# A change to a kernel

A Trainium2 kernel in Tile for eight cores. Each change is traced through the code before it is run; then its result is given, and at the end why.

## The inputs

From the reference program:

~~~python
D_MODEL = 1024
BATCH = 1
SEQ = 512
DEPTH = 2
GRID_W = 64
CTX_LEN = 256
HEAD_DIM = 64
ATTN_DIM = D_MODEL // 2
N_Q_HEADS = ATTN_DIM // HEAD_DIM
N_KV_HEADS = N_Q_HEADS // 4
Q_PER_KV = N_Q_HEADS // N_KV_HEADS
KV_DIM = N_KV_HEADS * HEAD_DIM
GMLP_DIM = D_MODEL - ATTN_DIM
GMLP_GROUP_DIM = 128
N_GMLP_GROUPS = GMLP_DIM // GMLP_GROUP_DIM
CHUNK = 128
MIX_DIM = ATTN_DIM + GMLP_DIM
IN_DIM = ATTN_DIM + 2 * KV_DIM + 2 * GMLP_DIM
FF_DIM = 4 * D_MODEL
Q_BLOCK = 128
ROPE_THETA = 10000.0
EPS = 1e-6
N_MOD = 6
kernel_name = "hybrid_gmlp_gqa_prefix_dit"
_drawn_inputs = setup_float32
def setup_float32(seed: int = 0) -> dict:
    key = jax.random.key(0)
    ks = jax.random.split(key, 17)
    f32 = jnp.float32
    nrm = lambda k, shape, s: (jax.random.normal(k, shape, f32) * s)
    gain = lambda k, shape: 1.0 + 0.02 * jax.random.normal(k, shape, f32)
    return {
        "x": nrm(ks[0], (BATCH, SEQ, D_MODEL), 1.0),
        "c": nrm(ks[1], (BATCH, D_MODEL), 1.0),
        "ctx": nrm(ks[2], (BATCH, CTX_LEN, D_MODEL), 1.0),
        "c_ctx": nrm(ks[3], (D_MODEL,), 1.0),
        "w_mod": nrm(ks[4], (DEPTH, D_MODEL, N_MOD * D_MODEL), D_MODEL ** -0.5),
        "b_mod": nrm(ks[5], (DEPTH, N_MOD * D_MODEL), 0.02),
        "norm1_g": gain(ks[6], (DEPTH, D_MODEL)),
        "w_in": nrm(ks[7], (DEPTH, D_MODEL, IN_DIM), D_MODEL ** -0.5),
        "q_norm_g": gain(ks[8], (DEPTH, HEAD_DIM)),
        "k_norm_g": gain(ks[9], (DEPTH, HEAD_DIM)),
        "gmlp_norm_g": gain(ks[10], (DEPTH, GMLP_DIM)),
        "w_spatial": nrm(ks[11], (DEPTH, N_GMLP_GROUPS, CHUNK, CHUNK), CHUNK ** -0.5),
        "b_spatial": gain(ks[12], (DEPTH, N_GMLP_GROUPS, CHUNK)),
        "w_out": nrm(ks[13], (DEPTH, MIX_DIM, D_MODEL), MIX_DIM ** -0.5),
        "norm2_g": gain(ks[14], (DEPTH, D_MODEL)),
        "w_ff1": nrm(ks[15], (DEPTH, D_MODEL, FF_DIM), D_MODEL ** -0.5),
        "w_ff2": nrm(ks[16], (DEPTH, FF_DIM, D_MODEL), FF_DIM ** -0.5),
    }
def setup_float32(seed=0):
    import zlib
    import numpy as np
    out = dict(_drawn_inputs(seed))
    spreads = {}
    factors = {'ctx': 3.367,
     'norm1_g': 4.145,
     'q_norm_g': 8.0,
     'k_norm_g': 8.0,
     'gmlp_norm_g': 7.095,
     'b_spatial': 7.271,
     'norm2_g': 2.863}
    for name, (base, spread) in spreads.items():
        noise = np.random.default_rng([zlib.crc32(name.encode()), seed]).standard_normal(out[name].shape)
        drawn = base * np.exp(spread * noise) if base else spread * noise
        out[name] = __import__('jax').numpy.asarray(drawn.astype(out[name].dtype))
    for name, factor in factors.items():
        out[name] = (out[name] * factor).astype(out[name].dtype)
    return out
def setup_inputs():
    return {k: jnp.asarray(v).astype(jnp.bfloat16) for k, v in setup_float32(0).items()}
~~~

## The kernel

This version passes the check below. Lines that stand in the diff are not repeated here, as marked.

~~~python
import numpy as np
import concourse.bass as bass
from concourse import mybir
BF = mybir.dt.bfloat16
F32 = mybir.dt.float32
ACTF = mybir.ActivationFunctionType
ALU = mybir.AluOpType
AX = mybir.AxisListType
ALL = ("core_a", "core_b", "hbm")
GROUPS = [list(range(8))]
EPS = 1e-6
def input_shard_spec():
    return {
        "c": (None, ALL),
        "c_ctx": (ALL,),
        "w_mod": (None, ALL, None),
        "w_ff1": (None, None, ALL),
        "w_ff2": (None, ALL, None),
        "w_spatial": (None, ("core_a", "core_b"), None, None),
        "b_spatial": (None, ("core_a", "core_b"), None),
        "gmlp_norm_g": (None, ("core_a", "core_b")),
    }
def rope_table():
    t = np.arange(512)
    inv = 10000.0 ** (-np.arange(16, dtype=np.float32) / 16)
    pos = np.stack([t // 64, t % 64], axis=1).astype(np.float32)
    ang = pos[:, :, None] * inv[None, None, :]
    cos, sin = np.cos(ang), np.sin(ang)
    c = np.stack([cos, cos], axis=2).reshape(512, 64)
    s = np.stack([-sin, sin], axis=2).reshape(512, 64)
# ... lines 31 to 42 stand in the diff
    def ct(name, shape, dt=F32):
        return cp.tile(shape, dt, name=name)
    def wt(tag, shape, dt=F32):
        return wp.tile(shape, dt, name=tag, tag=tag)
    def p1(shape, dt=F32):
# ... lines 48 to 108 stand in the diff
        part(640 + jk * 64, 64, w[:, :, 320:384])
        part(jg * 128, 128, w[:, :, 0:128])
# ... lines 111 to 127 stand in the diff
        S.dma_start(out=tab[:, g, 1], in_=ctab[bass.ds(2 * g + 1 - hs, 1)].rearrange("o p t d -> (o p) t d"))
    gq = ct("gq", [128, 2, 64], BF)
    gk = ct("gk", [128, 2, 64], BF)
    S.dma_start(out=gq[:], in_=ins["q_norm_g"][:, :].unsqueeze(0).broadcast_to([128, 2, 64]))
    S.dma_start(out=gk[:], in_=ins["k_norm_g"][:, :].unsqueeze(0).broadcast_to([128, 2, 64]))
    wsp = ct("wsp", [128, 2, 128], BF)
    S.dma_start(out=wsp[:], in_=ins["w_spatial"][:, :, :, :].rearrange("l o p q -> p (l o) q"))
    bsp = ct("bsp", [128, 2, 128], BF)
# ... lines 136 to 218 stand in the diff
            ss = p1([128, 32])
# ... lines 220 to 274 stand in the diff
            MS = ct(f"MS{l}", [128, 8, 2 if last else 3, 2, 16], BF)
            cidx = {2: 0, 0: 2, 1: 4}
            for g in order:
                Hg = H[0][g][:].rearrange("p r (k t) -> p r k t", k=8)
# ... lines 279 to 360 stand in the diff
                    for lo in range(0, nk * 128, 512):
                        hi = min(lo + 512, nk * 128)
                        T.matmul(ps[:, lo:hi], qT[r, g, :], kT[r, lo // 128:hi // 128, :].rearrange("p c t -> p (c t)"), start=True, stop=True)
                    mx = wt("mx", [128, 1])
# ... lines 365 to 383 stand in the diff
            rx = RX[l][:].rearrange("p (j h) (g t i) -> p j t g h i", h=2, t=2, i=16)
            py = p2([128, 8, 128])
# ... lines 386 to 394 stand in the diff
                V.tensor_tensor(t[:], py[:, :, g * 32:(g + 1) * 32], bk(m[:, 2, :, y]), ALU.mult)
                V.tensor_tensor(X[g][:], X[g][:], t[:], ALU.add)
                norm_send(l, 1, g, 1)
            for g in gs:
# ... lines 399 to 413 stand in the diff
                    for ni in range(2):
                        n = np_ * 2 + ni
                        for k in range(4):
                            T.matmul(pf[:, ni, :], wf2[l][:, k, n * 128:(n + 1) * 128], h1[:, k, :], start=(k == 0), stop=(k == 3))
                    o = FS[:, :, np_ * 2:np_ * 2 + 2, :]
                    i = pf[:].rearrange("p n (s t) -> p s n t", s=8)
                    if np_ % 2:
# ... lines 421 to 434 stand in the diff
                    px = p1([128, 2, 128], BF)
                    for k in range(8):
                        q = k // 2
# ... lines 438 to 445 stand in the diff
~~~

## The check

Each version is built for the chip and then run in the instruction-level simulator with its race detector on. The run must end, and the outputs must be finite and agree with the reference within bounds. A version can fail by a data race, a semaphore race, a deadlock, NaN or inf, wrong values, a read of memory that it has not written, or a refusal by the build. The simulator fills memory that was never written with NaN and refuses most reads of bytes that still belong to an earlier tile. Tile gives a tile its slot at its first write; tiles of one tag take their slots in the order in which the code first writes them, while other ready work may be reordered; a deadlock over slots is found when the kernel is built.

## Change 1, to the kernel above

~~~diff
--- before.py
+++ after.py
@@ -31,12 +31,8 @@
     return np.stack([c, s], axis=1).reshape(4, 128, 2, 64).astype(np.float32)
 def kernel(tc, ins, outs):
     nc = tc.nc
-    V, S, G, T, SY = nc.vector, nc.scalar, nc.gpsimd, nc.tensor, nc.sync
-    const = tc.sbuf_pool(name="const", bufs=1)
-    work = tc.sbuf_pool(name="work", bufs=2)
-    psA = tc.psum_pool(name="psA", bufs=2)
-    psB = tc.psum_pool(name="psB", bufs=4)
-    with const as cp, work as wp, psA as pa, psB as pb:
+    with tc.sbuf_pool(name="const", bufs=1) as cp, tc.sbuf_pool(name="work", bufs=2) as wp, \
+            tc.psum_pool(name="psA", bufs=2) as pa, tc.psum_pool(name="psB", bufs=4) as pb:
         body(tc, nc, ins, outs, cp, wp, pa, pb)
 def body(tc, nc, ins, outs, cp, wp, pa, pb):
     V, S, G, T, SY = nc.vector, nc.scalar, nc.gpsimd, nc.tensor, nc.sync
@@ -48,61 +44,41 @@
         return pb.tile(shape, dt, name="p1", tag="p1")
     def p2(shape, dt=F32):
         return pa.tile(shape, dt, name="p2", tag="p2")
-    I32 = mybir.dt.int32
-    def after(a, *bs):
-        for b_ in bs:
+    def gate(dma, ev):
+        if ev is not None:
             tc.add_manual_dep(
-                a.ins, b_.ins.name,
-                mybir.DependencyInfo(mybir.DependencyClass.NoSync, mybir.DependencyReason.DATA),
-                reason="activation table order")
-    def lnexp_table(*prev):
-        ld = S.preload_act_table_set("natural_log_exp_and_others")
-        after(ld, *prev)
-        return ld
-    def rsqrt_dve(x, shape):
-        y = wt("rq_y", shape)
-        a = wt("rq_a", shape)
-        V.tensor_scalar(y[:].bitcast(I32), x.bitcast(I32), 1, None, ALU.logical_shift_right)
-        V.tensor_scalar(y[:].bitcast(I32), y[:].bitcast(I32), -1.0, float(0x5F1FFFF9), ALU.mult, ALU.add)
-        for c0, c1 in ((-0.703952253, 1.68191391), (-0.5, 1.5), (-0.5, 1.5)):
-            V.scalar_tensor_tensor(a[:], y[:], c0, y[:], ALU.mult, ALU.mult)
-            V.tensor_tensor(a[:], a[:], x, ALU.mult)
-            V.scalar_tensor_tensor(y[:], a[:], c1, y[:], ALU.add, ALU.mult)
-        return y
-    pid_s = nc.sync.partition_id()
-    pid_a = nc.scalar.partition_id()
-    pid_v = nc.vector.partition_id()
-    jg = pid_s // 2
-    jk = pid_s // 4
-    hs = pid_a % 2
-    hv = (pid_v % 2) * 16
-    hw = 16 - hv
+                dma.ins, ev.ins.name,
+                mybir.DependencyInfo(mybir.DependencyClass.Sync, mybir.DependencyReason.DATA),
+                reason="load window")
+    S.preload_act_table_set("natural_log_exp_and_others")
     ctab = nc.inline_tensor(rope_table(), name="rope_tab")
-    ident_d = nc.inline_tensor(np.eye(128, dtype=np.float32), name="ident_tab")
     cc_f = ct("cc_f", [128, 2], BF)
     S.dma_start(out=cc_f[:, 0:1], in_=ins["c"][:, :].rearrange("o p -> p o"))
     S.dma_start(out=cc_f[:, 1:2], in_=ins["c_ctx"][:].unsqueeze(1))
     wmod = [cp.tile([128, 6144], BF, name="wmod0", tag="wmod")]
     SY.dma_start(out=wmod[0][:, 0:2048], in_=ins["w_mod"][0, :, 0:2048])
-    x_tok = ct("x_tok", [96, 1024], BF)
-    xv = ins["x"][:, :, :].rearrange("o (c s i) d -> (o s) c i d", c=4, s=8, i=16)
-    cv = ins["ctx"][:, :, :].rearrange("o (c s i) d -> (o s) c i d", c=2, s=8, i=16)
-    for c in range(4):
-        S.dma_start(out=x_tok[c * 16:(c + 1) * 16, :], in_=xv[bass.ds(pid_a, 1), c].rearrange("o i d -> (o i) d"))
-    for c in range(2):
-        S.dma_start(out=x_tok[64 + c * 16:64 + (c + 1) * 16, :], in_=cv[bass.ds(pid_a, 1), c].rearrange("o i d -> (o i) d"))
-    SY.dma_start(out=wmod[0][:, 2048:6144], in_=ins["w_mod"][0, :, 2048:6144])
     vec = ct("vec", [128, 128], BF)
     S.dma_start(out=vec[0:96, :], in_=ins["b_mod"][:, :].rearrange("l (a p) -> (l a) p", p=128))
     S.dma_start(out=vec[96:112, :], in_=ins["norm1_g"][:, :].rearrange("l (a p) -> (l a) p", p=128))
     S.dma_start(out=vec[112:128, :], in_=ins["norm2_g"][:, :].rearrange("l (a p) -> (l a) p", p=128))
-    ident = ct("ident", [128, 128], BF)
-    G.dma_start(out=ident[:], in_=ident_d[:, :])
+    pid_s = nc.sync.partition_id()
+    x_tok = ct("x_tok", [96, 1024], BF)
+    xv = ins["x"][:, :, :].rearrange("o (c s i) d -> (o s) c i d", c=4, s=8, i=16)
+    cv = ins["ctx"][:, :, :].rearrange("o (c s i) d -> (o s) c i d", c=2, s=8, i=16)
+    for c in range(2):
+        SY.dma_start(out=x_tok[64 + c * 16:64 + (c + 1) * 16, :], in_=cv[bass.ds(pid_s, 1), c].rearrange("o i d -> (o i) d"))
+    for c in range(4):
+        SY.dma_start(out=x_tok[c * 16:(c + 1) * 16, :], in_=xv[bass.ds(pid_s, 1), c].rearrange("o i d -> (o i) d"))
+    jg = pid_s // 2
+    jk = pid_s // 4
+    pid_v = nc.vector.partition_id()
+    hv = (pid_v % 2) * 16
+    hw = 16 - hv
     win, win_u, wout, wf1, wf2 = [], [], [], [], []
     wi = ins["w_in"]
-    def load_in(l):
+    def load_in(l, ev=None):
         def part(col, n, dst):
-            SY.dma_start(out=dst, in_=wi[l].rearrange("(k p) n -> p k n", p=128)[:, :, bass.ds(col, n)])
+            gate(SY.dma_start(out=dst, in_=wi[l].rearrange("(k p) n -> p k n", p=128)[:, :, bass.ds(col, n)]), ev)
         w = ct(f"win{l}", [128, 8, 384], BF)
         u = ct(f"wu{l}", [128, 8, 128], BF)
         part(512 + jk * 64, 64, w[:, :, 256:320])
@@ -111,17 +87,27 @@
         part(1280 + jg * 128, 128, w[:, :, 128:256])
         part(768 + jg * 128, 128, u[:])
         win.append(w); win_u.append(u)
-    def load_out(l):
+    def load_out(l, ev=None):
         w = cp.tile([128, 8, 1024], BF, name=f"wout{l}", tag="wout")
-        SY.dma_start(out=w[:], in_=ins["w_out"][l].rearrange("(k p) n -> p k n", p=128))
+        src = ins["w_out"][l].rearrange("(k p) n -> p k n", p=128)
+        for h in range(2):
+            gate(SY.dma_start(out=w[:, 4 * h:4 * h + 4], in_=src[:, 4 * h:4 * h + 4]), ev)
         wout.append(w)
-    def load_ff(l):
+    def load_f1(l, ev=None):
         a = ct(f"wf1_{l}", [128, 8, 512], BF)
-        SY.dma_start(out=a[:], in_=ins["w_ff1"][l].rearrange("(k p) n -> p k n", p=128))
+        gate(SY.dma_start(out=a[:], in_=ins["w_ff1"][l].rearrange("(k p) n -> p k n", p=128)), ev)
+        wf1.append(a)
+    def load_f2(l, ev=None):
         c = ct(f"wf2_{l}", [128, 4, 1024], BF)
-        SY.dma_start(out=c[:], in_=ins["w_ff2"][l].rearrange("(k p) n -> p k n", p=128))
-        wf1.append(a); wf2.append(c)
+        gate(SY.dma_start(out=c[:], in_=ins["w_ff2"][l].rearrange("(k p) n -> p k n", p=128)), ev)
+        wf2.append(c)
+    def load_mod1(ev):
+        w = cp.tile([128, 6144], BF, name="wmod1", tag="wmod")
+        gate(SY.dma_start(out=w[:], in_=ins["w_mod"][1]), ev)
+        wmod.append(w)
     load_in(0)
+    pid_a = nc.scalar.partition_id()
+    hs = pid_a % 2
     tab = ct("tab", [128, 2, 2, 2, 64])
     for g in range(2):
         S.dma_start(out=tab[:, g, 0], in_=ctab[bass.ds(hs + 2 * g, 1)].rearrange("o p t d -> (o p) t d"))
@@ -136,83 +122,74 @@
     S.dma_start(out=bsp[:], in_=ins["b_spatial"][:, :, :].rearrange("l o p -> o l p").broadcast_to([128, 2, 128]))
     gng_r = ct("gng_r", [2, 128], BF)
     S.dma_start(out=gng_r[:], in_=ins["gmlp_norm_g"][:, :])
-    load_out(0)
-    load_ff(0)
-    load_in(1)
-    load_ff(1)
+    ident = ct("ident", [128, 128], BF)
+    G.memset(ident[:], 1.0)
+    G.affine_select(out=ident[:], in_=ident[:], compare_op=ALU.is_equal, fill=0.0, base=0,
+                    pattern=[[-1, 128]], channel_multiplier=1)
     ones = ct("ones", [128, 128], BF)
     V.memset(ones[:], 1.0 / 1024)
-    RM = [ct(f"RM{l}", [128, 8, 96]) for l in range(2)]
+    RM = [ct("RM0a", [128, 8, 32]), ct("RM0b", [128, 8, 64]), ct("RM1", [128, 8, 96])]
     H = [[ct(f"H{b}_{g}", [128, 8, 256], BF) for g in range(3)] for b in range(2)]
     RX = [ct(f"RX{l}", [128, 8, 96 if l == 0 else 64], BF) for l in range(2)]
-    RF = [[ct(f"RF_{g}", [128, 8, 256], BF) for g in range(3)]] * 2
-    RO = [ct(f"RO{g}", [128, 8, 256], BF) for g in range(2)]
-    shared = [t[:] for t in RM + H[0] + H[1] + RX + RF[0] + RO]
-    nsem = 40
-    with tc.collective(replica_groups=GROUPS, shared_outs=shared, sems=nsem) as cc:
+    RF = [ct(f"RF_{g}", [128, 8, 256], BF) for g in range(3)]
+    shared = [t[:] for t in RM + H[0] + H[1] + RX + RF]
+    with tc.collective(replica_groups=GROUPS, shared_outs=shared, sems=32) as cc:
         sems = iter(cc.sems)
-        def ag(dst, src, pat="R p f -> S p R f"):
+        def send(dst, src, **kw):
             s = next(sems)
-            inc = cc.remote_dma_broadcast_einops(dst, src, remote_sem=s, repeat=pat)
+            inc = cc.remote_dma_broadcast_einops(dst, src, remote_sem=s, **kw)
             cc.wait_inc(s, inc, acquire=[dst])
-        def a2a(dst, src, pat="R p S f -> S p R f"):
-            s = next(sems)
-            inc = cc.remote_dma_broadcast_einops(dst, src, remote_sem=s, rearrange=pat)
-            cc.wait_inc(s, inc, acquire=[dst])
-        tabs = [lnexp_table()]
-        lnexps, gelus = [], []
+        def ag(dst, src):
+            send(dst, src, repeat="R p f -> S p R f")
+        def a2a(dst, src):
+            send(dst, src, rearrange="R p S f -> S p R f")
         cf = ct("cf", [128, 2])
         th = ct("th", [128, 2])
         V.tensor_copy(cf[:], cc_f[:])
         V.tensor_scalar(th[:], cf[:], -1.0, 80.0, ALU.mult, ALU.min)
-        a = S.activation(th[:], th[:], ACTF.Exp)
-        after(a, tabs[-1])
-        lnexps.append(a)
+        S.activation(th[:], th[:], ACTF.Exp)
         V.tensor_scalar(th[:], th[:], 1.0, None, ALU.add)
         V.reciprocal(th[:], th[:])
         V.tensor_tensor(cf[:], cf[:], th[:], ALU.mult)
         sc = ct("sc", [128, 4], BF)
         V.tensor_copy(sc[:, 0:2], cf[:])
         V.tensor_tensor(sc[:, 2:4], cf[:], sc[:, 0:2], ALU.subtract)
-        pv = p1([128, 128], BF)
-        T.transpose(pv[:], vec[:], ident[:])
         vecT = ct("vecT", [128, 128])
-        V.tensor_copy(vecT[:], pv[:])
-        pg = p1([128, 2], BF)
-        T.transpose(pg[:], gng_r[:], ident[0:2, 0:2])
         gng = ct("gng", [128, 2])
-        V.tensor_copy(gng[:], pg[:])
-        M = []
-        def mod_send(l):
-            ps = p1([128, 48, 4])
-            for f in range(48):
-                T.matmul(ps[:, f, :], wmod[l][:, f * 128:(f + 1) * 128], sc[:], start=True, stop=True)
-            mp = ct(f"mp{l}", [128, 96])
+        M = [ct(f"M{l}", [128, 6, 8, 2]) for l in range(2)]
+        A = [ct(f"A{l}", [128, 2, 8, 2]) for l in range(2)]
+        def mod_send(l, f0, f1, rm):
+            n = f1 - f0
+            ps = p1([128, n, 4])
+            for f in range(f0, f1):
+                T.matmul(ps[:, f - f0, :], wmod[l][:, f * 128:(f + 1) * 128], sc[:], start=True, stop=True)
+            mp = ct(f"mp{l}_{f0}", [128, 2 * n])
             V.tensor_reduce(mp[:].rearrange("p (f y) -> p f y", y=2), ps[:].rearrange("p f (x y) -> p f y x", x=2), AX.X, ALU.add)
-            ag(RM[l][:], mp[:])
-        def mod_recv(l):
-            m = ct(f"M{l}", [128, 6, 8, 2])
-            mf = m[:].rearrange("p a k y -> p (a k y)")
-            V.tensor_reduce(mf, RM[l][:].rearrange("p r f -> p f r"), AX.X, ALU.add)
-            m2 = m[:].rearrange("p a k y -> p (a k) y")
-            V.tensor_tensor(m2, m2, vecT[:, l * 48:(l + 1) * 48].unsqueeze(2).broadcast_to([128, 48, 2]), ALU.add)
-            A = ct(f"A{l}", [128, 2, 8, 2])
-            for n in range(2):
+            ag(rm[:], mp[:])
+        def mod_recv(l, f0, f1, rm, norms):
+            m = M[l]
+            mf = m[:].rearrange("p a k y -> p (a k y)")[:, 2 * f0:2 * f1]
+            V.tensor_reduce(mf, rm[:].rearrange("p r f -> p f r"), AX.X, ALU.add)
+            m2 = m[:].rearrange("p a k y -> p (a k) y")[:, f0:f1]
+            V.tensor_tensor(m2, m2, vecT[:, l * 48 + f0:l * 48 + f1].unsqueeze(2).broadcast_to([128, f1 - f0, 2]), ALU.add)
+            for n in norms:
                 gcol = vecT[:, 96 + n * 16 + l * 8:96 + n * 16 + l * 8 + 8]
-                V.tensor_scalar(A[:, n], m[:, 1 + 3 * n], 1.0, None, ALU.add)
-                V.tensor_tensor(A[:, n], A[:, n], gcol.unsqueeze(2).broadcast_to([128, 8, 2]), ALU.mult)
-            M.append((m, A))
-        mod_send(0)
-        wmod.append(cp.tile([128, 6144], BF, name="wmod1", tag="wmod"))
-        SY.dma_start(out=wmod[1][:], in_=ins["w_mod"][1])
+                V.scalar_tensor_tensor(A[l][:, n], m[:, 1 + 3 * n], 1.0, gcol.unsqueeze(2).broadcast_to([128, 8, 2]), ALU.add, ALU.mult)
+        mod_send(0, 0, 16, RM[0])
         X = [ct(f"X{g}", [128, 8, 32]) for g in range(3)]
         px = p1([128, 8, 96], BF)
         for k in range(8):
             T.transpose(px[:, k, :], x_tok[:, k * 128:(k + 1) * 128], ident[0:96, 0:96])
-        for g in range(3):
+        for g in (2, 0, 1):
             V.tensor_copy(X[g][:], px[:, :, g * 32:(g + 1) * 32])
+        pv = p1([128, 128], BF)
+        T.transpose(pv[:], vec[:], ident[:])
+        V.tensor_copy(vecT[:], pv[:])
         def bk(a):
             return a.unsqueeze(2).broadcast_to([128, 8, 32])
+        def ln_exp(dst, src, scale):
+            S.activation(dst, src, ACTF.Ln, bias=EPS, scale=scale)
+            S.activation(dst, dst, ACTF.Exp, scale=-0.5)
         def rstd_of(g):
             sq = wt("sq", [128, 8, 32], BF)
             S.activation(sq[:], X[g][:], ACTF.Square)
@@ -220,55 +197,54 @@
             for k in range(8):
                 T.matmul(ss[:], ones[:], sq[:, k, :], start=(k == 0), stop=(k == 7))
             rs = wt("rs", [128, 32])
-            a = S.activation(rs[:], ss[:], ACTF.Ln, bias=EPS)
-            after(a, tabs[-1])
-            b_ = S.activation(rs[:], rs[:], ACTF.Exp, scale=-0.5)
-            after(b_, tabs[-1])
-            lnexps.append(b_)
+            ln_exp(rs[:], ss[:], 1.0)
             return rs
-        def norm_send(l, n, g, hb):
-            m, A = M[l]
+        def norm_send(l, n, g, hb, rs=None):
             y = 1 if g == 2 else 0
-            rs = rstd_of(g)
+            rs = rs or rstd_of(g)
             t = wt("nt", [128, 8, 32])
-            V.tensor_tensor(t[:], X[g][:], bk(A[:, n, :, y]), ALU.mult)
+            V.tensor_tensor(t[:], X[g][:], bk(A[l][:, n, :, y]), ALU.mult)
             V.tensor_tensor(t[:], t[:], rs[:].unsqueeze(1).broadcast_to([128, 8, 32]), ALU.mult)
             hs_ = wt("hsend", [128, 8, 32], BF)
-            V.tensor_tensor(hs_[:], t[:], bk(m[:, 3 * n, :, y]), ALU.add)
+            V.tensor_tensor(hs_[:], t[:], bk(M[l][:, 3 * n, :, y]), ALU.add)
             ag(H[hb][g][:], hs_[:].rearrange("p k t -> p (k t)"))
         TC, TS = [], []
-        def swp(ap):
-            return ap.rearrange("p (a b f) -> p a b f", a=2, b=2)
-        for l in range(2):
+        def tables(l):
             tcl = ct(f"TC{l}", [128, 3, 4, 64])
             tsl = ct(f"TS{l}", [128, 2, 4, 64])
-            gqs = ct(f"gqs{l}", [128, 64])
-            G.tensor_scalar(gqs[:], gq[:, l], 0.125, None, ALU.mult)
-            for e in range(4):
-                gsrc = gqs[:] if e < 2 else gk[:, l]
-                G.tensor_copy(tcl[:, 2, e], gsrc)
-                for g in range(2):
-                    tb = tab[:, g, max(e - 2, 0)]
-                    G.tensor_tensor(tcl[:, g, e], tb[:, 0], gsrc, ALU.mult)
-                    o, s_, gg = swp(tsl[:, g, e]), swp(tb[:, 1]), swp(gsrc)
-                    for b in range(2):
-                        G.tensor_tensor(o[:, :, b], s_[:, :, b], gg[:, :, 1 - b], ALU.mult)
+            gs = wt("gains", [128, 2, 64])
+            gw = wt("gains_sw", [128, 2, 64])
+            V.tensor_scalar(gs[:, 0], gq[:, l], 0.125, None, ALU.mult)
+            V.tensor_copy(gs[:, 1], gk[:, l])
+            a, b = (t[:].rearrange("p e (a b f) -> p (e a) b f", a=2, b=2) for t in (gs, gw))
+            for h in range(2):
+                V.tensor_copy(b[:, :, h], a[:, :, 1 - h])
+            for e in range(2):
+                V.tensor_copy(tcl[:, 2, 2 * e:2 * e + 2], gs[:, e].unsqueeze(1).broadcast_to([128, 2, 64]))
+                for dst, gg, t in ((tcl, gs, 0), (tsl, gw, 1)):
+                    src = tab[:, :, :, t] if e else tab[:, :, 0, t].unsqueeze(2).broadcast_to([128, 2, 2, 64])
+                    V.tensor_tensor(dst[:, 0:2, 2 * e:2 * e + 2], src,
+                                    gg[:, e].unsqueeze(1).unsqueeze(1).broadcast_to([128, 2, 2, 64]), ALU.mult)
             TC.append(tcl); TS.append(tsl)
         wsT = ct("wsT", [128, 2, 128], BF)
-        for l in range(2):
-            pw = p1([128, 128], BF)
-            T.transpose(pw[:], wsp[:, l, :], ident[:])
-            V.tensor_copy(wsT[:, l, :], pw[:])
-        mod_recv(0)
+        mod_recv(0, 0, 16, RM[0], [0])
+        win_ev = []
         for l in range(2):
             last = l == 1
-            m, A = M[l]
+            m = M[l]
             order = [2, 0, 1]
             qgroups = [0, 1] if last else [2, 0, 1]
-            for g in order:
-                norm_send(l, 0, g, 0)
             if l == 0:
-                mod_send(1)
+                for g in order:
+                    norm_send(0, 0, g, 0)
+                tables(0)
+                for ll in range(2):
+                    pw = p1([128, 128], BF)
+                    T.transpose(pw[:], wsp[:, ll, :], ident[:])
+                    V.tensor_copy(wsT[:, ll, :], pw[:])
+                pg = p1([128, 2], BF)
+                T.transpose(pg[:], gng_r[:], ident[0:2, 0:2])
+                V.tensor_copy(gng[:], pg[:])
             kT = ct(f"kT{l}", [128, 6, 128], BF)
             Vt = ct(f"V{l}", [128, 6, 64], BF)
             qT = ct(f"qT{l}", [128, 3, 128], BF)
@@ -279,82 +255,85 @@
                 hasq = g in qgroups
                 HP = wt("HP", [128, 2, 8, 128], BF)
                 for e, off in ((0, hv), (1, hw)):
-                    V.tensor_copy(HP[:, e].rearrange("p k (r t) -> p r k t", r=8), Hg[:, :, :, bass.ds(off, 16)])
-                pz = [p1([128, 384]) for _ in range(2)]
+                    ev = V.tensor_copy(HP[:, e].rearrange("p k (r t) -> p r k t", r=8), Hg[:, :, :, bass.ds(off, 16)])
+                if l == 0 and g == order[-1]:
+                    gate(SY.dma_start(out=wmod[0][:, 2048:6144], in_=ins["w_mod"][0, :, 2048:6144]), ev)
+                    load_out(0); load_f1(0); load_f2(0)
+                pz = p2([128, 2, 512])
+                pkv = pz[:, 0, 0:256].rearrange("p (e c) -> p e c", e=2)
+                pq, pgu = pz[:, 1, 0:128], pz[:, 1, 128:384]
                 for e in range(2):
-                    lo = 0 if hasq and e == 0 else 256
                     for k in range(8):
-                        T.matmul(pz[e][:, lo:], HP[:, e, k, :], win[l][:, k, lo:], start=(k == 0), stop=(k == 7))
+                        T.matmul(pkv[:, e, :], HP[:, e, k, :], win[l][:, k, 256:384], start=(k == 0), stop=(k == 7))
+                    if hasq and e == 0:
+                        for k in range(8):
+                            T.matmul(pz[:, 1, 0:256], HP[:, 0, k, :], win[l][:, k, 0:256], start=(k == 0), stop=(k == 7))
+                if hasq:
+                    for k in range(8):
+                        T.matmul(pz[:, 1, 256:384], win_u[l][:, k, :], HP[:, 0, k, :], start=(k == 0), stop=(k == 7))
+                q0 = 0 if hasq else 2
                 z = wt("z", [128, 4, 64])
-                for e in range(2):
-                    S.copy(z[:, 2 + e, :], pz[e][:, 256:320])
-                    V.tensor_copy(Vt[:, cidx[g] + e, :], pz[e][:, 320:384])
+                rs = wt("rsk", [128, 4])
+                junk = wt("junk", [128, 64], BF)
+                S.copy(z[:, 2:4, :], pkv[:, :, 0:64])
                 if hasq:
-                    S.copy(z[:, 0:2, :], pz[0][:, 0:128].rearrange("p (h d) -> p h d", h=2))
-                    pu = p1([128, 128])
-                    for k in range(8):
-                        T.matmul(pu[:], win_u[l][:, k, :], HP[:, 0, k, :], start=(k == 0), stop=(k == 7))
-                q0 = 0 if hasq else 2
-                nq = 4 - q0
-                sq = wt("sqk", [128, 4, 64])
-                S.activation(sq[:, q0:], z[:, q0:], ACTF.Square)
-                rs = wt("rsk", [128, 4])
-                V.tensor_reduce(rs[:, q0:], sq[:, q0:], AX.X, ALU.add)
-                V.tensor_scalar(rs[:, q0:], rs[:, q0:], 1.0 / 64, EPS, ALU.mult, ALU.add)
-                if q0:
-                    V.memset(rs[:, 0:q0], 1.0)
-                rs = rsqrt_dve(rs[:], [128, 4])
+                    S.copy(z[:, 0:2, :], pq.rearrange("p (h d) -> p h d", h=2))
+                for e in range(q0, 4):
+                    src = pkv[:, e - 2, 0:64] if e >= 2 else pq[:, e * 64:(e + 1) * 64]
+                    S.activation(junk[:], src, ACTF.Square, accum_out=rs[:, e:e + 1])
+                ln_exp(rs[:, q0:], rs[:, q0:], 1.0 / 64)
+                S.copy(Vt[:, cidx[g]:cidx[g] + 2, :], pkv[:, :, 64:128])
                 t1 = wt("t1", [128, 4, 64])
                 V.tensor_tensor(t1[:, q0:], z[:, q0:], TC[l][:, g, q0:], ALU.mult)
                 if g != 2:
-                    t2 = wt("sqk", [128, 4, 64])
+                    t2 = wt("t2", [128, 4, 64])
                     zz = z[:, q0:].rearrange("p e (a b f) -> p (e a) b f", a=2, b=2)
                     to = t2[:, q0:].rearrange("p e (a b f) -> p (e a) b f", a=2, b=2)
                     tt = TS[l][:, g, q0:].rearrange("p e (a b f) -> p (e a) b f", a=2, b=2)
                     for b in range(2):
-                        V.tensor_tensor(to[:, :, b], zz[:, :, 1 - b], tt[:, :, b], ALU.mult)
+                        G.tensor_tensor(to[:, :, b], zz[:, :, 1 - b], tt[:, :, b], ALU.mult)
                     V.tensor_tensor(t1[:, q0:], t1[:, q0:], t2[:, q0:], ALU.add)
                 qk = wt("qk", [128, 6, 64], BF)
-                if hasq:
-                    V.tensor_tensor(qk[:, 0:2], t1[:, 0:2], rs[:, 0:2].unsqueeze(2).broadcast_to([128, 2, 64]), ALU.mult)
                 V.tensor_tensor(
                     qk[:, 2:6].rearrange("p (e u) d -> p e u d", u=2),
                     t1[:, 2:4].unsqueeze(2).broadcast_to([128, 2, 2, 64]),
                     rs[:, 2:4].unsqueeze(2).unsqueeze(3).broadcast_to([128, 2, 2, 64]), ALU.mult)
+                if hasq:
+                    V.tensor_tensor(qk[:, 0:2], t1[:, 0:2], rs[:, 0:2].unsqueeze(2).broadcast_to([128, 2, 64]), ALU.mult)
                 pt = p1([128, 3, 128], BF)
                 for e in range(0 if hasq else 1, 3):
                     T.transpose(pt[:, e, :], qk[:, 2 * e:2 * e + 2, :].rearrange("p e d -> p (e d)"), ident[:])
+                V.tensor_copy(kT[:, cidx[g]:cidx[g] + 2, :], pt[:, 1:3, :])
                 if hasq:
                     V.tensor_copy(qT[:, g, :], pt[:, 0, :])
-                V.tensor_copy(kT[:, cidx[g]:cidx[g] + 2, :], pt[:, 1:3, :])
                 if hasq:
-                    gg = wt("gg", [128, 128])
-                    ga = S.activation(gg[:], pz[0][:, 128:256], ACTF.Gelu_apprx_tanh)
-                    uT = wt("uT", [128, 128])
-                    gb = S.activation(uT[:], pu[:], ACTF.Gelu_apprx_tanh)
-                    after(ga, *lnexps)
-                    after(gb, *lnexps)
-                    gelus += [ga, gb]
+                    sg = wt("sg", [128, 256])
+                    S.activation(sg[:], pgu, ACTF.Square)
+                    V.scalar_tensor_tensor(sg[:], sg[:], 1.0 / 0.044715, pgu, ALU.add, ALU.mult)
+                    S.activation(sg[:], sg[:], ACTF.Exp, scale=-2.0 * 0.7978845608028654 * 0.044715)
+                    gu = wt("gu", [128, 2, 128])
+                    V.tensor_scalar(sg[:], sg[:], 1e30, 1.0, ALU.min, ALU.add)
+                    V.reciprocal(sg[:], sg[:])
+                    V.tensor_tensor(gu[:].rearrange("p a f -> p (a f)"), sg[:], pgu, ALU.mult)
                     st = wt("st", [128, 6])
-                    V.bn_stats(st[:], gg[:])
+                    V.bn_stats(st[:], gu[:, 0])
                     mv = wt("mv", [128, 2])
                     V.bn_aggr(mv[:], st[:])
-                    V.tensor_scalar(mv[:, 1:2], mv[:, 1:2], EPS, None, ALU.add)
-                    ry = rsqrt_dve(mv[:, 1:2], [128, 1])
+                    ln_exp(mv[:, 1:2], mv[:, 1:2], 1.0)
                     gn = wt("gn", [128, 128], BF)
-                    V.tensor_scalar(gn[:], gg[:], mv[:, 0:1], ry[:], ALU.subtract, ALU.mult)
+                    G.tensor_scalar(gn[:], gu[:, 0], mv[:, 0:1], mv[:, 1:2], ALU.subtract, ALU.mult)
                     pm = p1([128, 128])
                     T.matmul(pm[:], gn[:], wsT[:, l, :], start=True, stop=True)
                     tm = wt("tm", [128, 128])
                     V.scalar_tensor_tensor(tm[:], pm[:], gng[:, l:l + 1], bsp[:, l, :], ALU.mult, ALU.add)
-                    V.tensor_tensor(MS[:, :, g, 1, :], tm[:].rearrange("p (s i) -> p s i", s=8), uT[:].rearrange("p (s i) -> p s i", s=8), ALU.mult)
+                    G.tensor_tensor(MS[:, :, g, 1, :], tm[:].rearrange("p (s i) -> p s i", s=8), gu[:, 1].rearrange("p (s i) -> p s i", s=8), ALU.mult)
             if l == 0:
-                mod_recv(1)
-            tabs.append(lnexp_table(*gelus))
-            gelus.clear(); lnexps.clear()
+                mod_send(0, 16, 48, RM[1])
+                mod_recv(0, 16, 48, RM[1], [1])
+                tables(1)
             for g in qgroups:
                 nk = 2 if g == 2 else 6
-                po = [p1([128, 128]) for _ in range(2)]
+                o = wt("o", [128, 2, 64], BF)
                 for hd in range(2):
                     r = slice(hd * 64, hd * 64 + 64)
                     ps = p2([128, 1024])
@@ -365,19 +344,20 @@
                     V.tensor_reduce(mx[:], ps[:, 0:nk * 128], AX.X, ALU.max, negate=True)
                     P = wt("P", [128, 6, 128], BF)
                     sm = wt("sm", [128, 1])
-                    ex = S.activation(P[:, 0:nk].rearrange("p c t -> p (c t)"), ps[:, 0:nk * 128], ACTF.Exp, bias=mx[:], accum_out=sm[:])
-                    after(ex, tabs[-1])
-                    lnexps.append(ex)
+                    S.activation(P[:, 0:nk].rearrange("p c t -> p (c t)"), ps[:, 0:nk * 128], ACTF.Exp, bias=mx[:], accum_out=sm[:])
                     V.reciprocal(sm[:], sm[:])
-                    V.tensor_scalar(P[:, 0:nk], P[:, 0:nk], sm[:], None, ALU.mult)
                     ptp = p1([128, 6, 128], BF)
                     for c in range(nk):
                         T.transpose(ptp[:, c, :], P[:, c, :], ident[:])
                     PT = wt("PT", [128, 6, 128], BF)
                     V.tensor_copy(PT[:, 0:nk], ptp[:, 0:nk])
+                    po = p1([128, 64])
                     for c in range(nk):
-                        T.matmul(po[hd][r, :], Vt[:, c, :], PT[:, c, :], start=(c == 0), stop=(c == nk - 1))
-                    S.copy(MS[r, :, g, 0, :], po[hd][r, :].rearrange("p (s i) -> p s i", s=8))
+                        T.matmul(po[:], PT[:, c, :], Vt[:, c, :], start=(c == 0), stop=(c == nk - 1))
+                    S.activation(o[:, hd], po[:], ACTF.Copy, scale=sm[:])
+                pot = p1([128, 128], BF)
+                T.transpose(pot[:], o[:].rearrange("p h d -> p (h d)"), ident[:])
+                S.copy(MS[:, :, g, 0, :], pot[:].rearrange("p (s i) -> p s i", s=8))
             ng = 2 if last else 3
             nt = ng * 32
             a2a(RX[l][:], MS[:].rearrange("p s g t i -> p s (g t i)"))
@@ -386,9 +366,7 @@
             for n in range(8):
                 for kt in range(8):
                     T.matmul(py[:, n, 0:nt], wout[l][:, kt, n * 128:(n + 1) * 128], rx[:, kt % 4, kt // 4], start=(kt == 0), stop=(kt == 7))
-            gs = [0, 1] if last else [0, 1, 2]
-            if not last:
-                load_out(1)
+            gs = [0, 1] if last else [2, 0, 1]
             for g in gs:
                 y = 1 if g == 2 else 0
                 t = wt("yt", [128, 8, 32])
@@ -399,15 +377,15 @@
                 y = 1 if g == 2 else 0
                 Hg = H[1][g][:].rearrange("p r (k t) -> p r k t", k=8)
                 h1 = wt("h1", [128, 4, 256], BF)
-                for mp in range(2):
-                    pf = p1([128, 2, 256])
-                    for mi in range(2):
-                        for k in range(8):
-                            c0 = (mp * 2 + mi) * 128
-                            T.matmul(pf[:, mi, :], wf1[l][:, k, c0:c0 + 128], Hg[:, :, k, :], start=(k == 0), stop=(k == 7))
-                    rl = wt("rl", [128, 2, 256], BF)
-                    S.activation(rl[:], pf[:], ACTF.Relu)
-                    V.tensor_tensor(h1[:, mp * 2:mp * 2 + 2, :], rl[:], rl[:], ALU.mult)
+                pf = p2([128, 4, 256])
+                for mi in range(4):
+                    for k in range(8):
+                        ev = T.matmul(pf[:, mi, :], wf1[l][:, k, mi * 128:(mi + 1) * 128], Hg[:, :, k, :], start=(k == 0), stop=(k == 7))
+                if not last and g == gs[0]:
+                    load_mod1(ev); load_in(1); load_f1(1); load_out(1); load_f2(1)
+                rl = wt("rl", [128, 4, 256], BF)
+                S.activation(rl[:], pf[:], ACTF.Relu)
+                V.tensor_tensor(h1[:], rl[:], rl[:], ALU.mult)
                 FS = wt("FS", [128, 8, 8, 32], BF)
                 for np_ in range(4):
                     pf = p1([128, 2, 256])
@@ -421,14 +399,18 @@
                         S.copy(o, i)
                     else:
                         V.tensor_copy(o, i)
-                a2a(RF[l][g][:], FS[:].rearrange("p s n t -> p s (n t)"))
+                a2a(RF[g][:], FS[:].rearrange("p s n t -> p s (n t)"))
+                if not last and g == gs[0]:
+                    mod_send(1, 0, 48, RM[2])
+                    mod_recv(1, 0, 48, RM[2], [0, 1])
                 pr = p1([128, 8, 32])
                 for r in range(8):
-                    T.matmul(pr[:].rearrange("p n t -> p (n t)"), ident[:], RF[l][g][:, r, :], start=(r == 0), stop=(r == 7))
+                    T.matmul(pr[:].rearrange("p n t -> p (n t)"), ident[:], RF[g][:, r, :], start=(r == 0), stop=(r == 7))
                 t = wt("yt", [128, 8, 32])
                 V.tensor_tensor(t[:], pr[:], bk(m[:, 5, :, y]), ALU.mult)
                 if not last:
                     V.tensor_tensor(X[g][:], X[g][:], t[:], ALU.add)
+                    norm_send(1, 0, g, 0)
                 else:
                     xb = wt("xb", [128, 8, 32], BF)
                     V.tensor_tensor(xb[:], X[g][:], t[:], ALU.add)
@@ -438,8 +420,9 @@
                         T.transpose(px[q * 32:(q + 1) * 32, k % 2, :], xb[:, k, :], ident[:])
                     xo = wt("xo", [128, 256], BF)
                     V.tensor_copy(xo[:], px[:].rearrange("p a f -> p (a f)"))
-                    ag(RO[g][:], xo[:])
+                    ag(H[0][g][:], xo[:])
                     ov = outs[0][:, :, :].rearrange("o (c s i) (q f) -> o c q i s f", c=4, s=8, i=16, q=4)
                     for e in range(2):
                         for q in range(4):
-                            SY.dma_start(out=ov[0, 2 * g + e, q], in_=RO[g][q * 32 + e * 16:q * 32 + (e + 1) * 16])
+                            eng = SY if q % 2 else S
+                            eng.dma_start(out=ov[0, 2 * g + e, q], in_=H[0][g][q * 32 + e * 16:q * 32 + (e + 1) * 16])
~~~

### Trace

1. Hunks in order.
   - Pools are reopened inline: `psA` bufs=2, `psB` bufs=4, as before.
   - `after`, `lnexp_table` and `rsqrt_dve` go. `gate` adds a Sync edge, and one table preload stays.
   - x/ctx loads move to SY. `wmod[0]` is loaded in two parts. Loaders take `ev`.
   - `ident` is made on GpSimd. RM splits into 32, 64 and 96 columns, RO goes, RF is one list, and `sems=32`.
   - `mod_send`/`mod_recv` take a range, and `tables(l)` is rebuilt on VectorE.
   - Projections share one p2 tile `pz`. Gelu becomes Square/Exp/reciprocal.
   - Attention output is token-major, then transposed.
   - FF1 uses one p2 tile. Layer-1 loads, modulation and norms move into layer 0's FF loop. The result is gathered into `H[0][g]`.

2. Are 32 semaphores enough? Layer 0 has mod 2, norm1 3, RX 1, norm2 3 and RF 3, which is 12. Layer-1 modulation is 1 and its norm1 is 3, giving 16. RX is 1, norm2 2, RF 2 and output 2, giving 23. Each `next(sems)` is used once, so no wait shares a counter.

3. Modulation ranges. `mod_send(0, 0, 16, RM[0])` sends 2*16 = 32 columns, the width of RM0a. The range 16..48 sends 64 to RM0b, and 0..48 sends 96 to RM1. The first trip, f=0..15, reads `wmod[0]` columns 0..2047, which the first load wrote. f=16 starts at 2048 and f=47 ends at 6143, written by the gated load that precedes `mod_send(0, 16, 48, RM[1])` in program order.
   - Norm 0 needs `m[:, 0]` and `m[:, 1]`, f=0..15, which are ready. Gate `m[:, 2]` and norm 1's `m[:, 3]`, `m[:, 4]` come from the second receive, before attention. `vecT` is written before the first `mod_recv`.

4. Can the loads deadlock on slots? Tag `wmod` has one slot. `load_mod1` needs wmod0's readers finished, and the last, f=47 of layer 0, is issued before attention. `wout1` needs the `py` matmuls finished, also earlier. The gate `ev` is the last FF1 matmul of group 2, which needs `wf1_0`, loaded earlier on SY. The first gate waits for an HP copy of `H[0][1]`, which needs x, wmod columns 0..2047 and constants, all placed ahead of it. No edge points back.

5. PSUM. p2 holds 4 KiB, two banks; two slots make four banks, and p1's four slots make the other four. In `pz`, bank 0 holds k/v for e=0 and e=1, 128 columns each; bank 1 holds q/gate 0:256 and u 256:384.
   - Does one start destroy another group? Each group runs k=0..7 before the next in its bank starts. The Trainium skill's PSUM page says first_mm clears bits, not data, so finished columns survive. FF1 places mi=0,1 in bank 0 and mi=2,3 in bank 1, again closed in turn.

6. Unwritten reads. For layer 1, g=2, `hasq` is false and q0=2. z, rs and t1 are written and read from 2 on, qk from 2:6, pt from e=1, and kT takes pt[:, 1:3]. For q groups all four columns are filled. `accum_out` goes to fp32 `rs`. GpSimd's new operands (z, TS, t2, gu, mv, gn, tm, MS) are all SBUF, so the no-PSUM rule holds.

7. Tables. The old index `max(e - 2, 0)` gave 0,0,0,1 for e=0..3. The new code broadcasts index 0 for the q pair and takes both indices for the k pair. `gw` holds the halves swapped, matching `gg[:, :, 1 - b]`. The q scale 0.125 is in `gs[:, 0]`.

8. Attention. PT as stationary [keys, 128 queries] against Vt [keys, 64] gives [queries, 64]. `sm` is per query, so scaling after the sum equals scaling P before. The transpose of [128, (h d)] restores the MS rows the old code wrote per head.

9. Can a peer overwrite `H[0][g]` while it is read? In layer 0's FF a peer sends its layer-1 norm after receiving every core's RF[g]. Each RF follows that core's H[1], hence everyone's RX0, which needs all MS and so all HP copies. The final gather follows RF of layer 1, hence RX1, which needs the layer-1 HP copies. For H[1][g] in layer 1, RX1 needs every core's `norm_send(1, 0, g)`, which follows that core's FF reads of it. RF[g]'s second write follows H[1][g] from each core, built from X[g], updated after `pr` read RF. All chains close.

10. Gelu: with s = (x² + 1/0.044715)x, the Exp argument is -2·0.79788·(x + 0.044715x³), and x/(1+exp) is the tanh form. Does Exp overflow? Its argument passes 88.7 near x = -10.06. With `norm1_g` scaled by 4.145, projections have spread near 4 to 5, so such x occur and `sg` can hold inf.
    - The next instruction is `V.tensor_scalar(sg[:], sg[:], 1e30, 1.0, ALU.min, ALU.add)`. It turns inf into 1e30, the reciprocal is 1e-30, and the product is about -1e-29, finite and right. Nothing else reads `sg` between. Whether a transient inf in scratch counts against the run is not settled by a printed line.

11. No limit is passed.

12. No printed line gives an ordering, space, shape or value fault. The riskiest new access across cores is the gather into `H[0][g]`, closed by the RX1 chain; numerically it is the unclamped Exp, closed by `ALU.min` with 1e30. The forecast is a pass, with the transient inf the main remaining doubt.

Verdict before the run: it passes the check (chance of passing: 64 in 100).

### Result

The version produced NaN or inf.

~~~text
concourse.bass_interp.WorkerFailure: Worker process crashed during simulation: 1 (exit code 1), 2 (exit code 1), 3 (exit code 1), 4 (exit code 1), 5 (exit code 1), 6 (exit code 1), 7 (exit code 1), 8 (exit code 1)
Worker 1 raised bass_rust.NonfiniteError: dt.float32@sg_382_set:[[256, 128], [1, 256]]_acted has 604 nonfinite elements, 1.84326171875%
(The other workers' errors are in this exception's `raised`, and on stderr.)
~~~

## Trying a fix

Step 10 found this overflow and left open whether it counts. It does: the message's `sg`, [128, 256], is refused after the Exp activation, 604 of 32768 elements (1.84%), before `ALU.min` with 1e30 acts. The argument needs a bound before Exp; every other printed Exp is bounded.

~~~diff
--- before.py
+++ after.py
@@ -311,4 +311,5 @@
                     S.activation(sg[:], pgu, ACTF.Square)
                     V.scalar_tensor_tensor(sg[:], sg[:], 1.0 / 0.044715, pgu, ALU.add, ALU.mult)
+                    V.tensor_scalar(sg[:], sg[:], -900.0, None, ALU.max)
                     S.activation(sg[:], sg[:], ACTF.Exp, scale=-2.0 * 0.7978845608028654 * 0.044715)
                     gu = wt("gu", [128, 2, 128])
~~~

With `sg` held at -900 or above, the Exp argument is at most 64.2 and its result about 8e27, finite and below 1e30, so the later `ALU.min` no longer acts. Clamped elements give values near -1e-27 instead of still smaller ones, far below the bounds. No tile, semaphore or PSUM use is added. The risk left is a second fault, a race or wrong values, in the rest of the large change, which the early stop may have hidden. Chance of passing: 82 in 100.

The patched version passed the check.

The run confirms that bounding `sg` before Exp is enough to pass, with no second fault behind it; the patched version was not run on a chip. The patch keeps the inf out of `sg`. The old `ALU.min` already made the values that are used finite and near zero, so the patch changes them only negligibly and in effect only quiets the check. It adds no cross-engine ordering beyond the data dependence. It keeps every part of the change, at the price of one more VectorE instruction per gated group. The later `ALU.min` with 1e30 stays in the code, now without effect.

## Why change 1 failed

The deciding rule comes from the message: an activation's own result is checked for nonfinite values, whatever a later instruction does to it. A min that the next reader applies therefore comes too late, and the bound belongs on the input of Exp.

The original kernel used `ACTF.Gelu_apprx_tanh`, with no separate exponential to overflow.

On a chip the inf would be cut to 1e30 by the next reader, so only the checker objects (not run).

The trace in hindsight. Step 10 failed in its conclusion. It placed the overflow correctly and said that such x occur, then closed on "finite and right" because `ALU.min` follows. It left open whether "a transient inf in scratch counts against the run". Step 12 repeated the error: it said that no printed line gives a value fault and called the unclamped Exp "closed by `ALU.min` with 1e30".

The check lists "NaN or inf" among the failures and does not limit that entry to the outputs. The printed order shows the inf before any run: Exp writes `sg` first, and the min reads it afterwards. That made the open question a reason to forecast a failure.

The steps that bear most on the rest of the verdict hold: step 2 on the semaphores, step 3 on the modulation ranges and step 5 on the PSUM banks.

To carry over. When a library activation is replaced by an explicit Exp formula, bound the argument before the Exp for the largest inputs drawn; a min placed after it leaves an inf that this check reports.
